# A change to a kernel

A Trainium2 kernel in Tile for eight cores. Each change is traced through the code before it is run; then its result is given, and at the end why.

## The inputs

From the reference program:

~~~python
D_MODEL = 1024
BATCH = 1
SEQ = 1024
DEPTH = 1
MEM_LEN = 256
EXPAND = 2
D_MIX = EXPAND * D_MODEL
GLA_HEADS = 4
GLA_HEAD_K = 128
GLA_HEAD_V = 256
GLA_KEY_WIDTH = GLA_HEADS * GLA_HEAD_K
GLA_VAL_WIDTH = GLA_HEADS * GLA_HEAD_V
GLA_LOWRANK = 16
GLA_GATE_TAU = 16.0
HGRN_HEADS = 4
HGRN_HEAD_DIM = 128
HGRN_WIDTH = HGRN_HEADS * HGRN_HEAD_DIM
LB_FLOOR = 1e-30
XATTN_HEADS = 4
XATTN_HEAD_DIM = 128
XATTN_WIDTH = XATTN_HEADS * XATTN_HEAD_DIM
SPLIT_SIZES = (GLA_KEY_WIDTH, GLA_KEY_WIDTH, GLA_VAL_WIDTH, GLA_LOWRANK,
               HGRN_WIDTH, HGRN_WIDTH, HGRN_WIDTH,
               XATTN_WIDTH,
               D_MIX)
D_IN_PROJ = 6160
CHUNK = 16
NORM_EPS = 1e-6
kernel_name = "hybrid_gla_hgrn2_memxattn_parallel_heads"
_drawn_inputs = setup_float32
def setup_float32(seed: int = 0) -> dict:
    key = jax.random.key(0)
    ks = jax.random.split(key, 14)
    f32 = jnp.float32
    nrm = lambda k, shape, scale: (jax.random.normal(k, shape, f32) * scale).astype(f32)
    return {
        "x": nrm(ks[0], (BATCH, SEQ, D_MODEL), 1.0),
        "mem": nrm(ks[1], (BATCH, MEM_LEN, D_MODEL), 1.0),
        "norm_w": 1.0 + nrm(ks[2], (DEPTH, D_MODEL), 0.1),
        "w_in": nrm(ks[3], (DEPTH, D_MODEL, D_IN_PROJ), D_MODEL ** -0.5),
        "gla_w_gate_up": nrm(ks[4], (DEPTH, GLA_LOWRANK, GLA_KEY_WIDTH), GLA_LOWRANK ** -0.5),
        "gla_b_gate": nrm(ks[5], (DEPTH, GLA_KEY_WIDTH), 0.1),
        "gla_norm_w": 1.0 + nrm(ks[6], (DEPTH, GLA_HEAD_V), 0.1),
        "hgrn_lower_bounds": nrm(ks[7], (DEPTH, HGRN_WIDTH), 0.5),
        "hgrn_norm_w": 1.0 + nrm(ks[8], (DEPTH, HGRN_HEAD_DIM), 0.1),
        "mem_norm_w": 1.0 + nrm(ks[9], (DEPTH, D_MODEL), 0.1),
        "w_mem_kv": nrm(ks[10], (DEPTH, D_MODEL, 2 * XATTN_WIDTH), D_MODEL ** -0.5),
        "xattn_norm_w": 1.0 + nrm(ks[11], (DEPTH, XATTN_HEAD_DIM), 0.1),
        "w_out": nrm(ks[12], (DEPTH, D_MIX, D_MODEL), D_MIX ** -0.5),
        "final_norm_w": 1.0 + nrm(ks[13], (D_MODEL,), 0.1),
    }
def setup_float32(seed=0):
    import zlib
    import numpy as np
    out = dict(_drawn_inputs(seed))
    spreads = {}
    factors = {'gla_b_gate': 3.395}
    for name, (base, spread) in spreads.items():
        noise = np.random.default_rng([zlib.crc32(name.encode()), seed]).standard_normal(out[name].shape)
        drawn = base * np.exp(spread * noise) if base else spread * noise
        out[name] = __import__('jax').numpy.asarray(drawn.astype(out[name].dtype))
    for name, factor in factors.items():
        out[name] = (out[name] * factor).astype(out[name].dtype)
    return out
def setup_inputs():
    return {k: jnp.asarray(v).astype(jnp.bfloat16) for k, v in setup_float32(0).items()}
~~~

## The kernel

This version passes the check below. Parts that the changes do not touch are left out, as marked.

~~~python
import math
import concourse.bass as bass
from concourse import mybir
from concourse.kernels.custom_comms.operand import DstId, remote_transfer
from concourse.libnrt import PhysicalAddress, get_dma_mask_from_physical, logical_to_physical_core_id
BF = mybir.dt.bfloat16
F32 = mybir.dt.float32
AF = mybir.ActivationFunctionType
OP = mybir.AluOpType
EPS = 1e-6
LN_FLOOR = math.log(1e-30)
QSCALE = 128 ** -0.5
BIG = 1e30
SILU_MIN = -40.0
# ... lines 15 to 21 stand in the diff
    def __init__(self, tc, ins, outs):
        self.tc, self.nc, self.ins, self.outs = tc, tc.nc, ins, outs
    def consts(self, pool):
        nc = self.nc
        self.ident = pool.tile([128, 128], BF, name="ident")
        nc.gpsimd.memset(self.ident[:], 0.0)
        nc.gpsimd.affine_select(out=self.ident[:], in_=self.ident[:], pattern=[[-1, 128]], compare_op=OP.not_equal,
                                fill=1.0, base=0, channel_multiplier=1)
        self.eps = pool.tile([128, 1], F32, name="eps")
        nc.gpsimd.memset(self.eps[:], EPS)
        self.lnq = pool.tile([128, 1], F32, name="lnq")
        nc.gpsimd.memset(self.lnq[:], math.log(QSCALE))
        self.ones = pool.tile([128, 128], BF, name="ones")
        nc.gpsimd.memset(self.ones[:], 1.0)
        self.zeros = pool.tile([128, 512], F32, name="zeros")
        nc.gpsimd.memset(self.zeros[:], 0.0)
        self.mask = pool.tile([128, 128], mybir.dt.int16, name="mask")
# ... lines 39 to 86 stand in the diff
        nc = self.nc
        a = scr.tile([128, 512], F32, name="sp_a")
        nc.scalar.activation(a[:], z, AF.Abs)
        nc.scalar.activation(a[:], a[:], AF.Exp, scale=-1.0)
        l = scr.tile([128, 512], F32, name="sp_l")
        nc.scalar.activation(l[:], a[:], AF.Ln, bias=1.0)
        return l
    def silu(self, one, scr, g, w, name):
        nc = self.nc
        gs = scr.tile([128, 512], BF, name="si_g")
        nc.vector.tensor_scalar(gs[:], g[:], SILU_MIN, None, OP.max)
        e = scr.tile([128, 512], F32, name="si_e")
        nc.scalar.activation(e[:], gs[:], AF.Exp, scale=-1.0)
        nc.scalar.activation(e[:], e[:], AF.Ln, bias=1.0)
        sg = scr.tile([128, 512], BF, name="si_s")
        nc.scalar.activation(sg[:], e[:], AF.Exp, scale=-1.0)
        out = one.tile([128, 512], BF, name=name)
        nc.vector.scalar_tensor_tensor(out[:], gs[:], w, sg[:], OP.mult, OP.mult)
        return out
    def head_out(self, psum, scr, os, sgs, half, blk0, dv):
        nc = self.nc
        ssq = psum.tile([128, 512], F32, name="at")
        for b, o in enumerate(os):
            sq = scr.tile([128, 512], BF, name="ho_sq")
            nc.scalar.activation(sq[:], o[:], AF.Square)
            nc.tensor.matmul(ssq[:], lhsT=self.ones[:], rhs=sq[:], start=b == 0, stop=b == len(os) - 1)
        rs = scr.tile([128, 512], F32, name="ho_rs")
        nc.scalar.activation(rs[:], ssq[:], AF.Ln, bias=self.eps[:], scale=1.0 / dv)
        nc.scalar.activation(rs[:], rs[:], AF.Exp, scale=-0.5)
# ... lines 116 to 128 stand in the diff
    with tc.sbuf_pool(name="g1", bufs=1) as one, tc.sbuf_pool(name="g2", bufs=2) as two, \
            tc.psum_pool(name="gtp", bufs=2) as ptp, tc.psum_pool(name="gpj", bufs=4) as ppj, \
            tc.psum_pool(name="gat", bufs=2) as pat:
        wv = one.tile([128, NK, 272], BF, name="wv")
        nc.sync.dma_start(out=wv[:, :, 256:272], in_=kk.wslice(C_LR, 16))
        nc.sync.dma_start(out=wv[:, :, 0:256], in_=kk.wslice(C_GV + head * 256, 256))
        wup = one.tile([17, 128], BF, name="wup")
        nc.sync.dma_start(out=wup[0:16, :], in_=ins["gla_w_gate_up"][0, :, bass.ds(head * 128, 128)])
        nc.sync.dma_start(out=wup[16:17, :], in_=ins["gla_b_gate"][0:1, bass.ds(head * 128, 128)])
        wg = kk.load_w(one, C_G + head * 256, 256, "wg")
        wk = kk.load_w(one, C_GK + head * 128, 128, "wk")
        wq = kk.load_w(one, C_GQ + head * 128, 128, "wq")
        kk.load_wout()
        vsb = one.tile([128, 8, 256], BF, name="vsb")
        lrs = one.tile([128, 8, 16], BF, name="lrs")
        lrT = one.tile([17, S], BF, name="lrT")
        nc.vector.memset(lrT[:], 1.0)
# ... lines 146 to 153 stand in the diff
                nc.vector.tensor_copy(lrs[:, i, :], pv[:, 256:272])
                nc.scalar.copy(vsb[:, i, :], pv[:, 0:256])
        def z_stage(half):
            lp = ptp.tile([16, 4, 128], BF, name="tp")
            for n in range(4):
                nc.tensor.transpose(lp[:, n, :], lrs[:, half * 4 + n, :], kk.ident[:])
            nc.vector.tensor_copy(lrT[0:16, half * 512 : half * 512 + 512], lp[:].rearrange("p n s -> p (n s)"))
            z = pat.tile([128, 512], F32, name="at")
            nc.tensor.matmul(z[:], lhsT=wup[:], rhs=lrT[:, half * 512 : half * 512 + 512], start=True, stop=True)
            l = kk.softplus_tail(two, z[:])
            lf = two.tile([128, 512], F32, name="lf")
            nc.vector.scalar_tensor_tensor(lf[:], z[:], 0.0, l[:], OP.min, OP.subtract)
            c = one.tile([128, 4, 128], F32, name=f"c{half}")
            cf = c[:].rearrange("p n s -> p (n s)")
            nc.vector.tensor_tensor_scan(cf, lf[:], kk.zeros[:], 0.0 if half == 0 else cs[0][:, 3, 127:128], OP.add, OP.add)
            cs.append(c)
            d = two.tile([128, 4, 128], F32, name="d")
            nc.vector.tensor_tensor(d[:], c[:], c[:, :, 63:64].to_broadcast([128, 4, 128]), OP.subtract)
            df = d[:].rearrange("p n s -> p (n s)")
            eq = one.tile([128, 512], F32, name=f"eq{half}")
            nc.scalar.activation(eq[:], df, AF.Exp, bias=kk.lnq[:], scale=1.0 / 16)
            ek = one.tile([128, 512], F32, name=f"ek{half}")
            nc.scalar.activation(ek[:], df, AF.Exp, scale=-1.0 / 16)
            nc.vector.tensor_copy(pall[:, 1 + half * 4 : 5 + half * 4], c[:, :, 63])
            g = one.tile([128, 4], F32, name=f"g{half}")
            nc.vector.tensor_tensor(g[:], pall[:, 1 + half * 4 : 5 + half * 4], pall[:, half * 4 : 4 + half * 4], OP.subtract)
            nc.scalar.activation(g[:], g[:], AF.Exp, scale=1.0 / 16)
# ... lines 181 to 187 stand in the diff
            nc.vector.scalar_tensor_tensor(kt[:].rearrange("p n s -> p (n s)"), eks[half][:], BIG, kp[:], OP.min, OP.mult)
            qp = kk.proj(ppj, wq, half)
            qt = one.tile([128, 4, 128], BF, name=f"qt{half}")
            nc.vector.scalar_tensor_tensor(qt[:].rearrange("p n s -> p (n s)"), eqs[half][:], BIG, qp[:], OP.min, OP.mult)
            kts.append(kt), qts.append(qt)
        def scores(half):
            kt, qt = kts[half], qts[half]
            tp = ptp.tile([128, 4, 128], BF, name="tp")
            for n in range(4):
                nc.tensor.transpose(tp[:, n, :], kt[:, n, :], kk.ident[:])
            kT = one.tile([128, 4, 128], BF, name=f"kT{half}")
            nc.scalar.copy(kT[:], tp[:])
            kTs.append(kT)
            at = pat.tile([128, 512], F32, name="at")
            for n in range(4):
                nc.tensor.matmul(at[:, n * 128 : n * 128 + 128], lhsT=kt[:, n, :], rhs=qt[:, n, :], start=True, stop=True)
            a = one.tile([128, 4, 128], BF, name=f"a{half}")
            nc.gpsimd.memset(a[:], 0.0)
            nc.vector.copy_predicated(a[:], kk.mask[:].unsqueeze(1).to_broadcast([128, 4, 128]),
                                      at[:].rearrange("p (n s) -> p n s", n=4))
            As.append(a)
        state = [None]
        def values(half):
            qt, a, kT = qts[half], As[half], kTs[half]
            os = [ppj.tile([128, 512], F32, name="pj") for _ in range(2)]
            for n in range(4):
                ch = half * 4 + n
                u = state[0]
                if u is not None:
                    sb = two.tile([128, 256], BF, name="sb")
                    nc.scalar.activation(sb[:], u[:], AF.Copy, scale=gs[half][:, n : n + 1])
                for b in range(2):
                    o = os[b][:, n * 128 : n * 128 + 128]
                    nc.tensor.matmul(o, lhsT=vsb[:, ch, b * 128 : b * 128 + 128], rhs=a[:, n, :],
                                     start=True, stop=u is None)
                    if u is not None:
                        nc.tensor.matmul(o, lhsT=sb[:, b * 128 : b * 128 + 128], rhs=qt[:, n, :], start=False, stop=True)
                if ch < 7:
                    kv = pat.tile([128, 512], F32, name="at")
                    nc.tensor.matmul(kv[:, 0:256], lhsT=kT[:, n, :], rhs=vsb[:, ch, :], start=True, stop=True)
                    u2 = two.tile([128, 256], F32, name="u")
                    if u is None:
                        nc.vector.tensor_copy(u2[:], kv[:, 0:256])
                    else:
                        nc.vector.scalar_tensor_tensor(u2[:], u[:], gs[half][:, n : n + 1], kv[:, 0:256], OP.mult, OP.add)
                    state[0] = u2
# ... lines 234 to 245 stand in the diff
        qk(1)
        scores(1)
        gate(1, 1)
        values(1)
def hx_role(kk, head):
    tc, nc, ins = kk.tc, kk.nc, kk.ins
# ... lines 252 to 257 stand in the diff
            nc.sync.dma_start(out=ms[:], in_=ins["mem"][0, i * 128 : (i + 1) * 128, :])
            mss.append(ms)
        wmk = one.tile([128, NK, 256], BF, name="wmk")
# ... lines 261 to 293 stand in the diff
        kis = []
        for I in (1, 2):
            t = one.tile([128, 4, 4, 32], BF, name=f"ki{I}")
            nc.gpsimd.memset(t[:], 0.0)
            kis.append(t)
        c = one.tile([128, 1 + S], F32, name="c")
        nc.vector.memset(c[:, 0:1], 0.0)
        st, sgh, sgx, pTs = [], [], [], []
# ... lines 302 to 307 stand in the diff
            nc.scalar.copy(vsb[:, half * 4 : half * 4 + 4, :], pv[:].rearrange("p (n v) -> p n v", n=4))
        def z_stage(half):
            zp = kk.proj(ppj, whf, half)
            z = two.tile([128, 512], F32, name="z")
            nc.vector.tensor_scalar(z[:], zp[:], LN_FLOOR, None, OP.max)
            l = kk.softplus_tail(two, z[:])
            lf = two.tile([128, 512], F32, name="lf")
# ... lines 315 to 317 left out
            nc.vector.tensor_tensor_scan(cf, lf[:], kk.zeros[:], c[:, c0 : c0 + 1], OP.add, OP.add)
# ... lines 319 to 321 left out
            pb = c3[:, :, 15:16].to_broadcast([128, 16, 32])
            d = two.tile([128, 16, 32], F32, name="d")
            nc.vector.tensor_tensor(d[:], c3, pb, OP.subtract)
            eq = one.tile([128, 512], F32, name=f"eq{half}")
            nc.scalar.activation(eq[:], d[:].rearrange("p n s -> p (n s)"), AF.Exp)
            nc.gpsimd.tensor_tensor(z[:], z[:], c[:, c0 : c0 + 512], OP.add)
            du = two.tile([128, 16, 32], F32, name="du")
# ... lines 329 to 331 left out
            nc.scalar.activation(ktf, du[:].rearrange("p n s -> p (n s)"), AF.Exp, scale=-1.0)
# ... lines 333 to 335 left out
            nc.gpsimd.tensor_tensor(F[:], p4[:, :, 1:4].unsqueeze(3).to_broadcast([128, 4, 3, 4]),
                                    p4.unsqueeze(2).to_broadcast([128, 4, 3, 4]), OP.subtract)
            Ff = F[:].rearrange("p n i j -> p (n i j)")
            nc.gpsimd.tensor_scalar(Ff, Ff, 0.0, None, OP.min)
            nc.scalar.activation(Ff, Ff, AF.Exp)
            fq = one.tile([128, 4, 4], F32, name=f"fq{half}")
            prev = pall[:, half * 16 : half * 16 + 16].rearrange("p (n j) -> p n j", n=4)[:, :, 0:1]
            nc.vector.tensor_tensor(fq[:], p4, prev.to_broadcast([128, 4, 4]), OP.subtract)
            nc.scalar.activation(fq[:], fq[:], AF.Exp)
            st.append((kt, eq, F, fq))
        def x_scores(half):
            qp = kk.proj(ppj, wxq, half)
            xq = two.tile([128, 512], BF, name="xq")
            nc.scalar.copy(xq[:], qp[:])
            mx = two.tile([128, 4], F32, name="mx")
            sm = two.tile([128, 4], F32, name="sm")
            pr = two.tile([128, 4, 256], BF, name="pr")
            for m in range(2):
                sc = pat.tile([128, 2, 256], F32, name="at")
                for n in range(2):
                    nn = m * 2 + n
                    nc.tensor.matmul(sc[:, n, :], lhsT=xq[:, nn * 128 : nn * 128 + 128], rhs=mkT[:], start=True, stop=True)
                mm = mx[:, m * 2 : m * 2 + 2]
                nc.vector.tensor_reduce(mm, sc[:], mybir.AxisListType.X, OP.max)
                nc.vector.tensor_scalar(mm, mm, -QSCALE, None, OP.mult)
                for n in range(2):
                    nn = m * 2 + n
                    nc.scalar.activation(pr[:, nn, :], sc[:, n, :], AF.Exp, bias=mx[:, nn : nn + 1], scale=QSCALE,
                                         accum_out=sm[:, nn : nn + 1])
            nc.vector.reciprocal(sm[:], sm[:])
            for n in range(4):
                nc.vector.tensor_scalar(pr[:, n, :], pr[:, n, :], sm[:, n : n + 1], None, OP.mult)
            return pr
        def x_values(half, pr):
            pT = two.tile([128, 2, 4, 128], BF, name="pT")
            for j in range(2):
                tp = ptp.tile([128, 4, 128], BF, name="tp")
                for n in range(4):
                    nc.tensor.transpose(tp[:, n, :], pr[:, n, j * 128 : j * 128 + 128], kk.ident[:])
                nc.scalar.copy(pT[:, j], tp[:])
            o = ppj.tile([128, 512], F32, name="pj")
            for j in range(2):
                nc.tensor.matmul(o[:], lhsT=mv[:, j, :], rhs=pT[:, j].rearrange("p n s -> p (n s)"), start=j == 0, stop=j == 1)
            kk.head_out(pat, two, [o], [sgx[half]], half, 1, 128)
        state = [None]
        def hq_stage(half):
            kt, eq, F, fq = st[half]
            qp = kk.proj(ppj, whq, half)
            qt = two.tile([128, 4, 4, 32], BF, name="qt")
            nc.vector.scalar_tensor_tensor(qt[:].rearrange("p n j s -> p (n j s)"), eq[:], BIG, qp[:], OP.min, OP.mult)
            qs = two.tile([128, 4, 4, 32], BF, name="qs")
            nc.vector.tensor_tensor(qs[:].rearrange("p n j s -> p (n j) s"), qt[:].rearrange("p n j s -> p (n j) s"),
                                    fq[:].rearrange("p n j -> p (n j)").unsqueeze(2).to_broadcast([128, 16, 32]), OP.mult)
            return qt, qs
        def hgrn(half, qt, qs):
            kt, eq, F, fq = st[half]
            k3 = two.tile([128, 4, 4, 32], BF, name="k3")
            kI = [kt, kis[0], kis[1], k3]
            for I in (3, 2, 1):
                w = I + 1
                nc.vector.tensor_tensor(kI[I][:, :, 0:w, :], kt[:, :, 0:w, :],
                                        F[:, :, I - 1, 0:w].unsqueeze(3).to_broadcast([128, 4, w, 32]), OP.mult)
            tp = ptp.tile([128, 4, 128], BF, name="tp")
            for n in range(4):
                nc.tensor.transpose(tp[:, n, :], k3[:, n].rearrange("p j s -> p (j s)"), kk.ident[:])
            kT = two.tile([128, 4, 128], BF, name="kT")
            nc.scalar.copy(kT[:], tp[:])
            at = pat.tile([128, 512], F32, name="at")
            for n in range(4):
                for I in range(4):
                    nc.tensor.matmul(at[:, n * 128 + I * 32 : n * 128 + I * 32 + 32],
# ... lines 407 to 409 left out
            nc.vector.copy_predicated(a[:], kk.mask[:].unsqueeze(1).to_broadcast([128, 4, 128]),
                                      at[:].rearrange("p (n s) -> p n s", n=4))
            o = ppj.tile([128, 512], F32, name="pj")
            for n in range(4):
# ... lines 414 to 416 left out
                nc.tensor.matmul(on, lhsT=vsb[:, ch, :], rhs=a[:, n, :], start=True, stop=u is None)
                if u is not None:
                    ub = two.tile([128, 128], BF, name="ub")
                    nc.scalar.copy(ub[:], u[:])
                    nc.tensor.matmul(on, lhsT=ub[:], rhs=qs[:, n].rearrange("p j s -> p (j s)"), start=False, stop=True)
                if ch < 7:
                    kv = pat.tile([128, 512], F32, name="at")
                    nc.tensor.matmul(kv[:, 0:128], lhsT=kT[:, n, :], rhs=vsb[:, ch, :], start=True, stop=True)
                    u2 = two.tile([128, 128], F32, name="u")
                    if u is None:
                        nc.vector.tensor_copy(u2[:], kv[:, 0:128])
                    else:
                        nc.vector.scalar_tensor_tensor(u2[:], u[:], fq[:, n, 3:4], kv[:, 0:128], OP.mult, OP.add)
# ... lines 430 to 485 stand in the diff
                nc.sync.dma_start(out=wo[:, 4:8, b, :],
                                  in_=w[1024 + b * 512 : 1536 + b * 512, bass.ds(cb, 512)].rearrange("(r p) d -> p r d", p=128))
            for j in range(2):
# ... lines 489 to 545 stand in the diff
~~~

## The check

Each version is built for the chip and then run in the instruction-level simulator with its race detector on. The run must end, and the outputs must be finite and agree with the reference within bounds. A version can fail by a data race, a semaphore race, a deadlock, NaN or inf, wrong values, a read of memory that it has not written, or a refusal by the build. The simulator fills memory that was never written with NaN and refuses most reads of bytes that still belong to an earlier tile. Tile gives a tile its slot at its first write; tiles of one tag take their slots in the order in which the code first writes them, while other ready work may be reordered; a deadlock over slots is found when the kernel is built. The race detector takes semaphore waits and drains, with what follows from them, as order. Queue order serves between TensorE's matmuls and transposes, except in the row-tile case below; on another engine it does not order a compute instruction's write after an earlier compute instruction's read, whatever the distance. It also counts as data races, when nothing orders them, two engines on one PSUM bank and 32-partition quadrant, reads included; two matmuls from different row tiles of one tiling mode into one bank and quadrant; and two Pool instructions in which different Q7 cores both read or both write the same 16 partitions, the cores being counted from each operand's start partition. A wait on an engine's compute instruction covers its earlier compute instructions. Most reads of SBUF or PSUM bytes last written under another tensor's name are refused, padding included.

## Change 1, to the kernel above

~~~diff
--- before.py
+++ after.py
@@ -15,7 +15,6 @@
 GROUPS = [list(range(8))]
 S, D, NK = 1024, 1024, 8
 C_GQ, C_GK, C_GV, C_LR, C_HQ, C_HF, C_HI, C_XQ, C_G = 0, 512, 1024, 2048, 2064, 2576, 3088, 3600, 4112
-V_N, V_M, V_G, V_H, V_X = 0, 8, 16, 18, 19
 def input_shard_spec():
     return {}
 class K:
@@ -39,48 +38,60 @@
         nc.gpsimd.memset(self.mask[:], 1)
         nc.gpsimd.affine_select(out=self.mask[:], in_=self.mask[:], pattern=[[1, 128]], compare_op=OP.is_ge,
                                 fill=0.0, base=0, channel_multiplier=-1)
-    def load_vectors(self, pool, psum):
-        nc, ins = self.nc, self.ins
-        rows = pool.tile([20, 128], BF, name="vrows")
-        for name, at, n in (("norm_w", V_N, 8), ("mem_norm_w", V_M, 8), ("gla_norm_w", V_G, 2),
-                            ("hgrn_norm_w", V_H, 1), ("xattn_norm_w", V_X, 1)):
-            nc.scalar.dma_start(out=rows[at : at + n, :], in_=ins[name][0].rearrange("(k p) -> k p", p=128))
-        tp = psum.tile([128, 20], BF, name="tv")
-        nc.tensor.transpose(tp[:], rows[:], self.ident[0:20, 0:20])
-        self.vec = pool.tile([128, 20], F32, name="vec")
-        nc.vector.tensor_copy(self.vec[:], tp[:])
+    def load_vectors(self, pool, psum, rows, into, at):
+        nc = self.nc
+        n = rows.shape[0]
+        tp = psum.tile([128, 16], BF, name="tp")
+        nc.tensor.transpose(tp[:, 0:n], rows[:], self.ident[0:n, 0:n])
+        nc.vector.tensor_copy(into[:, at : at + n], tp[:, 0:n])
     def wslice(self, col, n):
         return self.ins["w_in"][0, :, bass.ds(col, n)].rearrange("(k p) c -> p k c", p=128)
     def load_w(self, pool, col, n, name):
         t = pool.tile([128, NK, n], BF, name=name)
         self.nc.sync.dma_start(out=t[:], in_=self.wslice(col, n))
         return t
-    def norm_rows(self, x_sb, scr, small):
-        nc = self.nc
-        ss = small.tile([128, 2], F32, name="ss")
-        junk = scr.tile([128, D], BF, name="junk")
-        nc.scalar.activation(junk[:, 0:512], x_sb[:, 0:512], AF.Square, accum_out=ss[:, 0:1])
-        nc.vector.scalar_tensor_tensor(junk[:, 512:D], x_sb[:, 512:D], 1.0, x_sb[:, 512:D], OP.mult, OP.mult,
-                                       accum_out=ss[:, 1:2])
-        rs = small.tile([128, 1], F32, name="rs")
-        nc.vector.tensor_tensor(rs[:], ss[:, 0:1], ss[:, 1:2], OP.add)
-        nc.scalar.activation(rs[:], rs[:], AF.Ln, bias=self.eps[:], scale=1.0 / D)
-        nc.scalar.activation(rs[:], rs[:], AF.Exp, scale=-0.5)
-        h = scr.tile([128, D], BF, name="h_sb")
-        nc.vector.tensor_scalar(h[:], x_sb[:], rs[:], None, OP.mult)
+    def norm_rows(self, x_sb, split, part=None, eng=None):
+        nc, scr = self.nc, self.sx
+        junk = scr.tile([128, D], BF, name="junk")[:]
+        rs = scr.tile([128, 1], F32, name="rs")[:]
+        if split:
+            ss = scr.tile([128, 2], F32, name="ss")
+            nc.scalar.activation(junk[:, 0:512], x_sb[:, 0:512], AF.Square, accum_out=ss[:, 0:1])
+            nc.vector.scalar_tensor_tensor(junk[:, 512:D], x_sb[:, 512:D], 1.0, x_sb[:, 512:D], OP.mult, OP.mult,
+                                           accum_out=ss[:, 1:2])
+            nc.vector.tensor_tensor(rs, ss[:, 0:1], ss[:, 1:2], OP.add)
+        else:
+            nc.scalar.activation(junk, x_sb, AF.Square, accum_out=rs)
+        nc.scalar.activation(rs, rs, AF.Ln, bias=self.eps[:], scale=1.0 / D)
+        nc.scalar.activation(rs, rs, AF.Exp, scale=-0.5)
+        src = x_sb if part is None else part
+        h = scr.tile([128, D], BF, name="h_sb")[:, 0 : src.shape[1]]
+        (eng or nc.vector).tensor_scalar(h, src, rs, None, OP.mult)
         return h
-    def transpose_rows(self, tp, h, k0, n):
-        for k in range(n):
-            self.nc.tensor.transpose(tp[:, k, :], h[:, (k0 + k) * 128 : (k0 + k + 1) * 128], self.ident[:])
+    def transposed(self, psum, h, vec, dst, eng=None):
+        nc = self.nc
+        for j in range(2):
+            tp = psum.tile([128, 4, 128], BF, name="tp")
+            for k in range(4):
+                nc.tensor.transpose(tp[:, k, :], h[:, (j * 4 + k) * 128 : (j * 4 + k + 1) * 128], self.ident[:])
+            nc.vector.tensor_tensor(dst[:, j * 4 : j * 4 + 4, :], tp[:],
+                                    vec[:, j * 4 : j * 4 + 4].unsqueeze(2).to_broadcast([128, 4, 128]), OP.mult)
+    def x_tile(self, psum, i):
+        self.transposed(psum, self.norm_rows(self.xt[i][:], i == 0, eng=self.nc.vector if i == 0 else self.nc.gpsimd), self.vecn,
+                        self.hT0[:, :, i * 128 : (i + 1) * 128])
     def h_rhs(self, k, half):
-        return self.hT[k // 4][:, half * 4 : half * 4 + 4, k % 4, :]
+        if half == 0:
+            return self.hT0[:, k, :].rearrange("p (r s) -> p r s", r=4)
+        return self.hT1[:, k // 4 * 4 : k // 4 * 4 + 4, k % 4, :]
     def h_lhsT(self, k, i):
-        return self.hT[k // 4][:, i, k % 4, :]
+        if i < 4:
+            return self.hT0[:, k, i * 128 : (i + 1) * 128]
+        return self.hT1[:, k // 4 * 4 + i - 4, k % 4, :]
     def proj(self, psum, w, half, name="pj"):
         nc = self.nc
         p = psum.tile([128, 512], F32, name=name)
         for k in range(NK):
-            nc.tensor.matmul(p[:].rearrange("c (n s) -> c n s", n=4), lhsT=w[:, k, :], rhs=self.h_rhs(k, half),
+            nc.tensor.matmul(p[:].rearrange("c (r s) -> c r s", r=4), lhsT=w[:, k, :], rhs=self.h_rhs(k, half),
                              start=k == 0, stop=k == NK - 1)
         return p
     def softplus_tail(self, scr, z):
@@ -116,13 +127,13 @@
         for b, (o, sg) in enumerate(zip(os, sgs)):
             t = scr.tile([128, 512], BF, name="ho_t")
             nc.vector.tensor_tensor(t[:], o[:], rs[:], OP.mult)
-            mine = self.mine[half]
-            nc.vector.tensor_tensor(mine[:, 0:4, blk0 + b, :], t[:].rearrange("p (n s) -> p n s", n=4),
-                                    sg[:].rearrange("p (n s) -> p n s", n=4), OP.mult)
-            nc.gpsimd.tensor_copy(mine[:, 4:8, blk0 + b, :], mine[:, 0:4, blk0 + b, :])
+            nc.vector.tensor_tensor(self.mine[half][:].rearrange("p (h n) b s -> p h n b s", h=2)[:, :, :, blk0 + b, :],
+                                    t[:].rearrange("p (n s) -> p n s", n=4).unsqueeze(1).to_broadcast([128, 2, 4, 128]),
+                                    sg[:].rearrange("p (n s) -> p n s", n=4).unsqueeze(1).to_broadcast([128, 2, 4, 128]), OP.mult)
     def send_mix(self, half):
-        self.inc[half] = self.a2a.remote_dma_broadcast_einops(
-            self.every[half][:], self.mine[half][:].rearrange("p r b s -> p r (b s)"), remote_sem=self.a2a.sems[half],
+        sem = self.cc.sems[1 + half]
+        self.inc[half] = self.cc.remote_dma_broadcast_einops(
+            self.every[half][:], self.mine[half][:].rearrange("p r b s -> p r (b s)"), remote_sem=sem,
             rearrange="R p S f -> S p R f")
 def gla_role(kk, head):
     tc, nc, ins = kk.tc, kk.nc, kk.ins
@@ -146,8 +157,13 @@
         pall = one.tile([128, 9], F32, name="pall")
         nc.vector.memset(pall[:], 0.0)
         cs, eqs, eks, gs, sgs, qts, kts, As, kTs = [], [], [], [], [[], []], [], [], [], []
+        rows = one.tile([2, 128], BF, name="vrows")
+        nc.scalar.dma_start(out=rows[:], in_=ins["gla_norm_w"][0].rearrange("(k p) -> k p", p=128))
+        vec = one.tile([128, 2], F32, name="vec")
         def v_stage(half):
             for i in range(half * 4, half * 4 + 4):
+                if 0 < i < 4:
+                    kk.x_tile(ptp, i)
                 pv = ppj.tile([128, 512], F32, name="pj")
                 for k in range(NK):
                     nc.tensor.matmul(pv[:, 0:272], lhsT=kk.h_lhsT(k, i), rhs=wv[:, k, :], start=k == 0, stop=k == NK - 1)
@@ -181,7 +197,7 @@
             eqs.append(eq), eks.append(ek), gs.append(g)
         def gate(half, b):
             gp = kk.proj(ppj, wg[:, :, b * 128 : b * 128 + 128], half)
-            sgs[half].append(kk.silu(one, two, gp, kk.vec[:, V_G + b : V_G + b + 1], f"sg{half}{b}"))
+            sgs[half].append(kk.silu(one, two, gp, vec[:, b : b + 1], f"sg{half}{b}"))
         def qk(half):
             kp = kk.proj(ppj, wk, half)
             kt = one.tile([128, 4, 128], BF, name=f"kt{half}")
@@ -234,12 +250,13 @@
             kk.head_out(pat, two, os, sgs[half], half, 0, 256)
             kk.send_mix(half)
         v_stage(0)
+        kk.load_vectors(one, ptp, rows, vec, 0)
         z_stage(0)
         gate(0, 0)
         gate(0, 1)
-        qk(0)
         v_stage(1)
         z_stage(1)
+        qk(0)
         scores(0)
         gate(1, 0)
         values(0)
@@ -252,6 +269,9 @@
     with tc.sbuf_pool(name="h1", bufs=1) as one, tc.sbuf_pool(name="h2", bufs=2) as two, \
             tc.psum_pool(name="htp", bufs=2) as ptp, tc.psum_pool(name="hpj", bufs=4) as ppj, \
             tc.psum_pool(name="hat", bufs=2) as pat:
+        whi = kk.load_w(one, C_HI + head * 128, 128, "whi")
+        whf = kk.load_w(one, C_HF + head * 128, 128, "whf")
+        wxq = kk.load_w(one, C_XQ + head * 128, 128, "wxq")
         mss = []
         for i in range(2):
             ms = one.tile([128, D], BF, name=f"ms{i}")
@@ -261,33 +281,31 @@
         for j in range(2):
             nc.sync.dma_start(out=wmk[:, :, j * 128 : j * 128 + 128],
                               in_=ins["w_mem_kv"][0, :, bass.ds(j * 512 + head * 128, 128)].rearrange("(k p) c -> p k c", p=128))
-        whf = kk.load_w(one, C_HF + head * 128, 128, "whf")
-        whi = kk.load_w(one, C_HI + head * 128, 128, "whi")
-        wxq = kk.load_w(one, C_XQ + head * 128, 128, "wxq")
-        whg = kk.load_w(one, C_G + 1024 + head * 128, 128, "whg")
         whq = kk.load_w(one, C_HQ + head * 128, 128, "whq")
         wxg = kk.load_w(one, C_G + 1536 + head * 128, 128, "wxg")
+        whg = kk.load_w(one, C_G + 1024 + head * 128, 128, "whg")
         kk.load_wout()
+        rows = one.tile([10, 128], BF, name="vrows")
+        for name, at, n in (("mem_norm_w", 0, 8), ("hgrn_norm_w", 8, 1), ("xattn_norm_w", 9, 1)):
+            nc.scalar.dma_start(out=rows[at : at + n, :], in_=ins[name][0].rearrange("(k p) -> k p", p=128))
+        vec = one.tile([128, 10], F32, name="vec")
         mT = one.tile([128, NK, 256], BF, name="mT")
-        for i in range(2):
-            h = kk.norm_rows(mss[i], two, two)
-            for kh in range(2):
-                tp = ptp.tile([128, 4, 128], BF, name="tp")
-                kk.transpose_rows(tp, h, kh * 4, 4)
-                nc.vector.tensor_tensor(mT[:, kh * 4 : kh * 4 + 4, i * 128 : (i + 1) * 128], tp[:],
-                                        kk.vec[:, V_M + kh * 4 : V_M + kh * 4 + 4].unsqueeze(2).to_broadcast([128, 4, 128]), OP.mult)
         mkT = one.tile([128, 256], BF, name="mkT")
         mv = one.tile([128, 2, 128], BF, name="mv")
-        pm = ppj.tile([128, 512], F32, name="pj")
-        for k in range(NK):
-            nc.tensor.matmul(pm[:, 0:256], lhsT=wmk[:, k, 0:128], rhs=mT[:, k, :], start=k == 0, stop=k == NK - 1)
-        nc.vector.tensor_copy(mkT[:], pm[:, 0:256])
-        pm = ppj.tile([128, 512], F32, name="pj")
-        for j in range(2):
+        def memory():
+            kk.load_vectors(one, ptp, rows, vec, 0)
+            for i in range(2):
+                kk.transposed(ptp, kk.norm_rows(mss[i][:], False, eng=nc.gpsimd), vec, mT[:, :, i * 128 : (i + 1) * 128])
+            pm = ppj.tile([128, 512], F32, name="pj")
             for k in range(NK):
-                nc.tensor.matmul(pm[:, j * 128 : j * 128 + 128], lhsT=mT[:, k, j * 128 : j * 128 + 128],
-                                 rhs=wmk[:, k, 128:256], start=k == 0, stop=k == NK - 1)
-        nc.vector.tensor_copy(mv[:], pm[:, 0:256].rearrange("p (a b) -> p a b", a=2))
+                nc.tensor.matmul(pm[:, 0:256], lhsT=wmk[:, k, 0:128], rhs=mT[:, k, :], start=k == 0, stop=k == NK - 1)
+            nc.vector.tensor_copy(mkT[:], pm[:, 0:256])
+            pm = ppj.tile([128, 512], F32, name="pj")
+            for j in range(2):
+                for k in range(NK):
+                    nc.tensor.matmul(pm[:, j * 128 : j * 128 + 128], lhsT=mT[:, k, j * 128 : j * 128 + 128],
+                                     rhs=wmk[:, k, 128:256], start=k == 0, stop=k == NK - 1)
+            nc.vector.tensor_copy(mv[:], pm[:, 0:256].rearrange("p (a b) -> p a b", a=2))
         vsb = one.tile([128, 8, 128], BF, name="vsb")
         pall = one.tile([128, 33], F32, name="pall")
         nc.vector.memset(pall[:], 0.0)
@@ -302,6 +320,8 @@
         def v_stage(half):
             pv = ppj.tile([128, 512], F32, name="pj")
             for n in range(4):
+                if half == 0 and n > 0:
+                    kk.x_tile(ptp, n)
                 for k in range(NK):
                     nc.tensor.matmul(pv[:, n * 128 : n * 128 + 128], lhsT=kk.h_lhsT(k, half * 4 + n), rhs=whi[:, k, :],
                                      start=k == 0, stop=k == NK - 1)
@@ -430,56 +450,63 @@
                     state[0] = u2
             kk.head_out(pat, two, [o], [sgh[half]], half, 0, 128)
         def gates(w, col, half, name, into):
-            into.append(kk.silu(one, two, kk.proj(ppj, w, half), kk.vec[:, col : col + 1], name))
-        for half in range(2):
-            z_stage(half)
-            v_stage(half)
-            pr = x_scores(half)
-            gates(wxg, V_X, half, f"xsg{half}", sgx)
-            q = hq_stage(half)
-            x_values(half, pr)
-            gates(whg, V_H, half, f"hsg{half}", sgh)
-            hgrn(half, *q)
-            kk.send_mix(half)
+            into.append(kk.silu(one, two, kk.proj(ppj, w, half), vec[:, col : col + 1], name))
+        v_stage(0)
+        z_stage(0)
+        memory()
+        pr = x_scores(0)
+        z_stage(1)
+        gates(wxg, 9, 0, "xsg0", sgx)
+        q = hq_stage(0)
+        x_values(0, pr)
+        gates(whg, 8, 0, "hsg0", sgh)
+        hgrn(0, *q)
+        kk.send_mix(0)
+        pr = x_scores(1)
+        v_stage(1)
+        q = hq_stage(1)
+        gates(whg, 8, 1, "hsg1", sgh)
+        hgrn(1, *q)
+        gates(wxg, 9, 1, "xsg1", sgx)
+        x_values(1, pr)
+        kk.send_mix(1)
 def kernel(tc, ins, outs):
     nc = tc.nc
     kk = K(tc, ins, outs)
     pid = nc.partition_id()
     head = pid % 4
     cb = (pid // 4) * 512
-    with tc.sbuf_pool(name="base", bufs=1) as base:
+    with tc.sbuf_pool(name="base", bufs=1) as base, tc.sbuf_pool(name="sx", bufs=2) as kk.sx:
         xi = base.tile([128, D], BF, name="xi")
-        nc.sync.dma_start(out=xi[:], in_=ins["x"][0, bass.ds(pid * 128, 128), :])
+        nc.sync.dma_start(out=xi[:], in_=ins["x"][0, bass.ds(head * 128 + 512, 128), :])
+        xh = base.tile([128, 512], BF, name="xh")
+        nc.sync.dma_start(out=xh[:], in_=ins["x"][0, bass.ds(head * 128 + 512, 128), bass.ds(cb, 512)])
+        hrows = base.tile([4, 128], BF, name="hrows")
+        nc.sync.dma_start(out=hrows[:], in_=ins["norm_w"][0, bass.ds(cb, 512)].rearrange("(k p) -> k p", p=128))
+        vrows = base.tile([8, 128], BF, name="nrows")
+        nc.scalar.dma_start(out=vrows[:], in_=ins["norm_w"][0].rearrange("(k p) -> k p", p=128))
+        kk.xt = [base.tile([128, D], BF, name=f"xt{i}") for i in range(4)]
+        for i in range(4):
+            nc.scalar.dma_start(out=kk.xt[i][:], in_=ins["x"][0, i * 128 : (i + 1) * 128, :])
         nc.scalar.preload_act_table_set("natural_log_exp_and_others")
         kk.consts(base)
-        kk.hT = [base.tile([128, 8, 4, 128], BF, name=f"hT{j}") for j in range(2)]
+        kk.hT0 = base.tile([128, NK, 512], BF, name="hT0")
+        kk.hT1 = base.tile([128, 8, 4, 128], BF, name="hT1")
         kk.mine = [base.tile([128, 8, 2, 128], BF, name=f"mine{j}") for j in range(2)]
         kk.every = [base.tile([128, 8, 256], BF, name=f"every{j}") for j in range(2)]
+        kk.vecn = base.tile([128, 8], F32, name="vecn")
         kk.inc = [0, 0]
-        own = [base.tile([128, 4, 128], BF, name=f"own{j}") for j in range(2)]
+        own = base.tile([128, 4, 128], BF, name="own")
+        vech = base.tile([128, 4], F32, name="vech")
         wo = base.tile([128, 8, 2, 512], BF, name="wo")
         xo = [base.tile([128, 512], BF, name=f"xo{j}") for j in range(2)]
         fw = base.tile([128, 512], BF, name="fw")
         yb = [base.tile([128, 514], BF, name=f"yb{j}") for j in range(2)]
         gath = [base.tile([128, 8, 514], BF, name=f"gath{j}") for j in range(2)]
         fin = [base.tile([128, 4, D], BF, name=f"fin{j}") for j in range(2)]
-        with tc.psum_pool(name="px", bufs=1) as px, tc.sbuf_pool(name="sx", bufs=1) as sx:
-            kk.load_vectors(base, px)
-            h = kk.norm_rows(xi, sx, sx)
-            for j in range(2):
-                tp = px.tile([128, 4, 128], BF, name=f"tx{j}")
-                kk.transpose_rows(tp, h, j * 4, 4)
-                nc.vector.tensor_tensor(own[j][:], tp[:],
-                                        kk.vec[:, j * 4 : j * 4 + 4].unsqueeze(2).to_broadcast([128, 4, 128]), OP.mult)
-        with tc.collective(replica_groups=GROUPS, shared_outs=[t[:] for t in kk.hT], sems=2) as cc:
-            incs = [cc.remote_dma_broadcast_einops(kk.hT[j][:].rearrange("p r k s -> p r (k s)"),
-                                                   own[j][:].rearrange("p k s -> p (k s)"), remote_sem=cc.sems[j],
-                                                   repeat="R p f -> S p R f") for j in range(2)]
-            for j in range(2):
-                cc.wait_inc(cc.sems[j], incs[j], acquire=[kk.hT[j][:]])
         def load_wout():
             w = ins["w_out"][0]
-            nc.vector.tensor_copy(wo[0:1, :, :, 0:1], kk.hT[1][0:1, :, 0:2, 0:1])
+            nc.vector.tensor_copy(wo[0:1, :, :, 0:1], kk.hT1[0:1, :, 0:2, 0:1])
             for b in range(2):
                 nc.sync.dma_start(out=wo[:, 0:4, b, :], in_=w[0:1024, bass.ds(cb, 512)].rearrange("(r b p) d -> p b r d", b=2, p=128)[:, b])
             for b in range(2):
@@ -489,57 +516,77 @@
                 nc.sync.dma_start(out=xo[j][:], in_=ins["x"][0, bass.ds((pid % 4) * 128 + j * 512, 128), bass.ds(cb, 512)])
             nc.sync.dma_start(out=fw[:], in_=ins["final_norm_w"][bass.ds(cb, 512)].unsqueeze(0).to_broadcast([128, 512]))
         kk.load_wout = load_wout
-        with tc.collective(replica_groups=GROUPS, shared_outs=[t[:] for t in kk.every], sems=2) as kk.a2a:
+        def gather(cc, j):
+            for arm in tc.SwitchCoreId([mybir.EngineType.Pool], n=128):
+                lg = arm.logical
+                rank = lg % 8
+                node = arm.node_id_4 & 1 if hasattr(arm, "node_id_4") else 0
+                phys0 = logical_to_physical_core_id(lg - rank, node, trn_type="TRN2")
+                pa = PhysicalAddress.from_phys(phys0)
+                masks = [get_dma_mask_from_physical(logical_to_physical_core_id(lg - rank + r, node, trn_type="TRN2"), phys0)
+                         for r in range(8)]
+                sem = cc.sems[3 + j]
+                cc.remote_dma_fused([remote_transfer(dst_ids=[DstId(rid=pa.rid, pnc=pa.pnc)], dma_engine_mask=masks[rank],
+                                                     remote_sem=sem.sem, src=yb[j][:], dst=gath[j][:, rank, :])])
+                if rank == 0:
+                    cc.wait_inc(sem, sum(bin(m).count("1") for m in masks), acquire=[gath[j][:]])
+        def finish_rows(fo, j):
+            g = gath[j]
+            sv = fo.tile([128, 8], F32, name="sv")
+            nc.vector.tensor_tensor(sv[:], g[:, :, 512], g[:, :, 513], OP.add)
+            rs = fo.tile([128, 4], F32, name="rs")
+            nc.vector.tensor_tensor(rs[:], sv[:, 0:4], sv[:, 4:8], OP.add)
+            nc.scalar.activation(rs[:], rs[:], AF.Ln, bias=kk.eps[:], scale=1.0 / D)
+            nc.scalar.activation(rs[:], rs[:], AF.Exp, scale=-0.5)
+            for t in range(4):
+                dst = fin[j][:, t].rearrange("p (h f) -> p h f", h=2)
+                src = g[:].rearrange("p (h t) f -> p t h f", h=2)[:, t, :, 0:512]
+                if t < 3:
+                    nc.vector.tensor_scalar(dst, src, rs[:, t : t + 1], None, OP.mult)
+                else:
+                    nc.scalar.activation(dst, src, AF.Copy, scale=rs[:, t : t + 1])
+            for t in range(2):
+                (nc.sync, nc.scalar)[t].dma_start(out=outs[0][0, j * 512 + t * 256 : j * 512 + t * 256 + 256].rearrange("(t p) d -> p t d", p=128),
+                                                  in_=fin[j][:, t * 2 : t * 2 + 2, :])
+        with tc.collective(replica_groups=GROUPS, shared_outs=[kk.hT1[:]] + [t[:] for t in kk.every] + [t[:] for t in gath],
+                           sems=5) as kk.cc:
+            cc = kk.cc
+            with tc.psum_pool(name="px", bufs=2) as px:
+                kk.load_vectors(base, px, vrows, kk.vecn, 0)
+                kk.x_tile(px, 0)
+                kk.load_vectors(base, px, hrows, vech, 0)
+                h = kk.norm_rows(xi[:], True, xh[:])
+                tp = px.tile([128, 4, 128], BF, name="tp")
+                for k in range(4):
+                    nc.tensor.transpose(tp[:, k, :], h[:, k * 128 : (k + 1) * 128], kk.ident[:])
+                nc.vector.tensor_tensor(own[:], tp[:], vech[:].unsqueeze(2).to_broadcast([128, 4, 128]), OP.mult)
+            inc = cc.remote_dma_broadcast_einops(kk.hT1[:].rearrange("p r k s -> p r (k s)"), own[:].rearrange("p k s -> p (k s)"),
+                                                 remote_sem=cc.sems[0], repeat="R p f -> S p R f")
+            cc.wait_inc(cc.sems[0], inc, acquire=[kk.hT1[:]])
             with tc.If(pid < 4) as cmp:
                 gla_role(kk, head)
             with cmp.Else():
                 hx_role(kk, head)
             for j in range(2):
-                kk.a2a.wait_inc(kk.a2a.sems[j], kk.inc[j], acquire=[kk.every[j][:]])
-        with tc.psum_pool(name="po", bufs=2) as po, tc.sbuf_pool(name="fo", bufs=2) as fo:
-            with tc.collective(replica_groups=GROUPS, shared_outs=[t[:] for t in gath], sems=2) as cc:
+                cc.wait_inc(cc.sems[1 + j], kk.inc[j], acquire=[kk.every[j][:]])
+            with tc.psum_pool(name="po", bufs=2) as po, tc.sbuf_pool(name="fo", bufs=2) as fo:
+                ps = []
                 for j in range(2):
                     p = po.tile([128, 512], F32, name="po")
                     for e in range(16):
                         r, b = e // 2, e % 2
                         nc.tensor.matmul(p[:], lhsT=kk.every[j][:, r, b * 128 : b * 128 + 128], rhs=wo[:, r, b, :],
                                          start=e == 0, stop=e == 15)
+                    ps.append(p)
+                for j in range(2):
                     y = fo.tile([128, 512], F32, name="y")
-                    nc.vector.tensor_tensor(y[:], p[:], xo[j][:], OP.add)
+                    nc.vector.tensor_tensor(y[:], ps[j][:], xo[j][:], OP.add)
                     junk = fo.tile([128, 512], BF, name="junk")
                     ss = fo.tile([128, 1], F32, name="ss")
                     nc.scalar.activation(junk[:], y[:], AF.Square, accum_out=ss[:])
+                    nc.vector.tensor_tensor(yb[j][:, 0:512], y[:], fw[:], OP.mult)
                     nc.vector.tensor_copy(yb[j][:, 512:513], ss[:])
                     nc.vector.tensor_tensor(yb[j][:, 513:514], ss[:], yb[j][:, 512:513], OP.subtract)
-                    nc.vector.tensor_tensor(yb[j][:, 0:512], y[:], fw[:], OP.mult)
-                    for arm in tc.SwitchCoreId([mybir.EngineType.Pool], n=128):
-                        lg = arm.logical
-                        rank = lg % 8
-                        node = arm.node_id_4 & 1 if hasattr(arm, "node_id_4") else 0
-                        phys0 = logical_to_physical_core_id(lg - rank, node, trn_type="TRN2")
-                        pa = PhysicalAddress.from_phys(phys0)
-                        masks = [get_dma_mask_from_physical(logical_to_physical_core_id(lg - rank + r, node, trn_type="TRN2"), phys0)
-                                 for r in range(8)]
-                        cc.remote_dma_fused([remote_transfer(dst_ids=[DstId(rid=pa.rid, pnc=pa.pnc)], dma_engine_mask=masks[rank],
-                                                             remote_sem=cc.sems[j].sem, src=yb[j][:], dst=gath[j][:, rank, :])])
-                        if rank == 0:
-                            cc.wait_inc(cc.sems[j], sum(bin(m).count("1") for m in masks), acquire=[gath[j][:]])
-            with tc.If(pid == 0):
-                for j in range(2):
-                    g = gath[j]
-                    sv = fo.tile([128, 8], F32, name="sv")
-                    nc.vector.tensor_tensor(sv[:], g[:, :, 512], g[:, :, 513], OP.add)
-                    rs = fo.tile([128, 4], F32, name="rs")
-                    nc.vector.tensor_tensor(rs[:], sv[:, 0:4], sv[:, 4:8], OP.add)
-                    nc.scalar.activation(rs[:], rs[:], AF.Ln, bias=kk.eps[:], scale=1.0 / D)
-                    nc.scalar.activation(rs[:], rs[:], AF.Exp, scale=-0.5)
-                    for t in range(4):
-                        dst = fin[j][:, t].rearrange("p (h f) -> p h f", h=2)
-                        src = g[:].rearrange("p (h t) f -> p t h f", h=2)[:, t, :, 0:512]
-                        if t % 2 == 0:
-                            nc.vector.tensor_scalar(dst, src, rs[:, t : t + 1], None, OP.mult)
-                        else:
-                            nc.scalar.activation(dst, src, AF.Copy, scale=rs[:, t : t + 1])
-                    for t in range(2):
-                        nc.sync.dma_start(out=outs[0][0, j * 512 + t * 256 : j * 512 + t * 256 + 256].rearrange("(t p) d -> p t d", p=128),
-                                          in_=fin[j][:, t * 2 : t * 2 + 2, :])
+                    gather(cc, j)
+                    with tc.If(pid == 0):
+                        finish_rows(fo, j)
~~~

### Trace

1. Hunks in order.
- `V_N...` constants go. `load_vectors` becomes one transpose per vector group, on tag "tp".
- `norm_rows` draws from the outer pool `sx` (bufs 2: junk, rs, ss, h_sb) and has a non-split form and an engine choice. `transposed`, `x_tile`, `hT0` and `hT1` are new; `h_rhs` and `h_lhsT` are rewritten.
- `head_out` writes both halves of `mine` with one DVE instruction, and the Pool copy goes. `send_mix` uses `cc.sems[1 + half]`.
- gla: own `vec`, x tiles 1 to 3 inside `v_stage(0)`, `qk(0)` after `z_stage(1)`.
- hx: weight loads reordered, `memory()`, new stage order.
- `kernel`: every core normalises the first half of x itself; only the second half is exchanged. One collective with five semaphores; `gather` and `finish_rows` run inside it.

2. Vector loads. `rows` has n = 2, 4, 8 or 10, and `tp[:, 0:n]` holds bf16. Does an odd-count transpose clobber a neighbour? The Trainium skill's PSUM page says a 2-byte transpose writes pairs of slots as aligned words; all four counts are even and start at column 0. The copy reads only 0:n. In hx, rows 0:8, 8:9 and 9:10 are each filled by a DMA before the transpose of ten. Columns 8 and 9 are what `gates(whg, 8, ...)` and `gates(wxg, 9, ...)` take, and `memory()` comes before both. In gla, `load_vectors` precedes `gate(0, 0)`. Nothing reads `vec` unwritten.

3. `norm_rows`. Split: ACT writes ss 0:1, DVE writes ss 1:2, DVE adds into rs. Non-split: `accum_out=rs` writes rs, then Ln and Exp work on it in place. With `part=xh[:]`, src is [128, 512] and h is cut to 512; the caller reads k = 0..3, so 0:512. The sum of squares still covers all of `xi`. The Pool form `tensor_scalar(h, src, rs, ...)` touches only SBUF, and all operands start at partition 0, so each Q7 core keeps its own 16 partitions.

4. `sx` slots. The h_sb order is x_tile(0), xi, then x_tile(1) on slot 0, x_tile(2) on slot 1, x_tile(3) on slot 0. Each h is consumed by PE transposes issued immediately after its write in code order, so every release precedes the next need. hx adds two more in `memory()` with the same pattern. Can the If and Else both drawing from one outer pool block? Each branch's tiles have all their readers in that branch, so no release depends on a later write.

5. hT0 coverage. x_tile(0) writes columns 0:128 before the If. gla's v_stage(0) runs i = 0 without x_tile, then i = 1, 2, 3 each with x_tile(i) before `h_lhsT(k, i)`. hx does the same with n. The first `proj(..., 0)` is in z_stage(0), after all four tiles, in both roles. The transposed pair writes k = 0..3 and 4..7, filling all eight.

6. hT1 indices. Core r sends x rows 512 + (r % 4)·128 and k range (r // 4)·4 onward into slot r. `h_lhsT` for i = 5, k = 6 reads `hT1[:, 4 + 1, 2, :]`: core 5, row tile 1 of the second half, feature block 4 + 2 = 6. That agrees. `h_rhs(6, 1)` takes slots 4:8, k 2. `vech` comes from `norm_w` at cb, matching that feature half.

7. PSUM. px uses two banks and closes before the roles; the roles use 2 + 4 + 2 = 8. In hx's v_stage, `pv` stays open while transposes run. Does a transpose clear its written-bits? The PSUM page confines clearing to the bank that is written, and "tp" has other banks. Each n group in `pv` also ends before the next starts. The row groups of small transposes all begin at partition 0, so no second row tile appears there.

8. `head_out`. Output is [128, 2, 4, 128] inside `mine`, inputs broadcast over the first free dimension. Three free dimensions: does the instruction accept them? The DVE operand page gives `s3s3d3_tt` three 3-D patterns, and the kernel's `kI[I][:, :, 0:w, :]` multiply is also three-deep. Values: slots 0:4 and 4:8 both receive the product, as before. gla fills blocks 0 and 1; hx fills 0 and 1 from hgrn and x_values before each `send_mix`.

9. hx order. z_stage(1) now precedes hq_stage(0). Its scan starts from `c[:, c0 : c0 + 1]`, left by half 0. `st[0]` must survive: eq and fq are named per half. The allocations of kt and F fall in left-out lines; there are only two halves, so two slots or per-half names would both suffice, but those lines are not printed. Second half: `v_stage(1)` precedes hgrn(1), and `pr` of half 1 lives alongside at most one earlier pr. The state u alternates between two slots. At half 1, sgx[1] is appended just before x_values(1) and sgh[1] before hgrn(1).

10. gla order. z_stage(1) uses `cs[0]` and its own eq, ek and g names; qk(0) then reads eqs[0] and eks[0] from bufs-1 tiles with per-half names. kts[0] is appended before scores(0). Lists stay in half order.

11. Semaphores. Index 0 serves hT1, 1 and 2 the mix, 3 and 4 the gathers: five, each with one wait of its full count. Can an increment for gather 0 meet the wait of gather 1? No, the semaphores differ. The receiving buffers hT1, every and gath are all in `shared_outs` and nothing reads them before their acquire: `load_wout` reads `hT1[0:1, :, 0:2, 0:1]` after its wait, in the roles.

12. Progress. Core 0 sends its j = 0 rows, waits for everyone's, runs `finish_rows(fo, 0)`, then sends j = 1. The other cores have no `wait_inc` in `gather`, and their sends depend on `every`, which both roles have already sent. The Pool wait for hT1 sits before x_tile(1)'s Pool work, but every core's `own` needs only x_tile(0)'s neighbours on ACT, DVE and PE. No cycle forms.

13. The tail. The two `po` banks are both held until y reads them. fo tags y, junk, ss, sv and rs are each written twice, for two slots. `finish_rows` previously ran after the collective closed; now it reads gath straight after the arm's `wait_inc(..., acquire=[gath[j][:]])` on core 0. That acquire names gath as its written operand, so the DVE reads follow it. t = 0..2 on DVE and t = 3 on ACT fill fin; the DMA of 2:4 depends on both. yb columns 0:512, 512 and 513 are all written before the send.

14. Space. The base tiles come to roughly 103 KiB with sx about 8 KiB more; most of that stood already, and the roles gain little.

15. Weighing: no printed line yields a fault. The riskiest new access is core 0's read of `g[:, :, 512]` inside the open collective, after an acquire within a switch arm; the `acquire=[gath[j][:]]` line closes it. Next is the use of `sx` in both branches. The forecast is a pass, with residual doubt about those two and the unprinted kt and F lines.

Verdict before the run: it passes the check (chance of passing: 77 in 100).

### Result

The version was refused by the build.

~~~text
ValueError: Not enough space for pool "h2" with 59.625 kb per partition, max_allocated=0 in MemoryType.SB. There was 53.21875 kb per partition left
Pool allocated at kernel.py:314
~~~

## Trying a fix

The message says that `h2` wants 59.625 kb per partition and finds 53.21875 left, so 6.40625 are missing. The printed tags of `two` in `hx_role`, with `softplus_tail`, `silu` and `head_out`, sum to 29.8125 kb, twice 59.625. Moving `junk`, `h_sb`, `ss` and `rs` out of `h2` saved 8.125, but `sx` now holds the same 8.125 open across the roles. `base` gained `xt` (8), `xh` (1) and two row tiles (0.5) and lost 1 on `own`. Step 14 counted no role pool. The repair has to free 6.40625 kb while `h2` is open. `fin` holds 16 kb in `base` although only `finish_rows` touches it, after the role pools close, and it is no shared output. Drawing it from `fo` leaves the roles' buffers and the exchange alone. `g1` and `g2` come to about 80 kb by their printed tiles, so they likely fit.

~~~diff
--- before.py
+++ after.py
@@ -504,5 +504,4 @@
         yb = [base.tile([128, 514], BF, name=f"yb{j}") for j in range(2)]
         gath = [base.tile([128, 8, 514], BF, name=f"gath{j}") for j in range(2)]
-        fin = [base.tile([128, 4, D], BF, name=f"fin{j}") for j in range(2)]
         def load_wout():
             w = ins["w_out"][0]
@@ -533,4 +532,5 @@
         def finish_rows(fo, j):
             g = gath[j]
+            fin = fo.tile([128, 4, D], BF, name="fin")
             sv = fo.tile([128, 8], F32, name="sv")
             nc.vector.tensor_tensor(sv[:], g[:, :, 512], g[:, :, 513], OP.add)
@@ -540,5 +540,5 @@
             nc.scalar.activation(rs[:], rs[:], AF.Exp, scale=-0.5)
             for t in range(4):
-                dst = fin[j][:, t].rearrange("p (h f) -> p h f", h=2)
+                dst = fin[:, t].rearrange("p (h f) -> p h f", h=2)
                 src = g[:].rearrange("p (h t) f -> p t h f", h=2)[:, t, :, 0:512]
                 if t < 3:
@@ -548,5 +548,5 @@
             for t in range(2):
                 (nc.sync, nc.scalar)[t].dma_start(out=outs[0][0, j * 512 + t * 256 : j * 512 + t * 256 + 256].rearrange("(t p) d -> p t d", p=128),
-                                                  in_=fin[j][:, t * 2 : t * 2 + 2, :])
+                                                  in_=fin[:, t * 2 : t * 2 + 2, :])
         with tc.collective(replica_groups=GROUPS, shared_outs=[kk.hT1[:]] + [t[:] for t in kk.every] + [t[:] for t in gath],
                            sems=5) as kk.cc:
~~~

Sixteen kb leave `base`, so `h2` should find 69.21875 and keep about 9.6 spare. In the tail `fo` grows by 16 kb to about 22, where the role pools are already closed. `fin` takes one of two slots per half, is written whole by its four instructions before the two DMAs read it, and is drawn inside the If as `sv` and `rs` are. The main risk is a second fault in the reordered stages or the open collective, which the build never reached. Chance of passing: 74 in 100.

The patched version passed the check.

The run confirms that `fin` in `fo` lets the pools fit and that the stages behind the build pass the check; the patched version was not run on a chip. The patch cures the shortage, adds no order and gives up nothing, since each half keeps its own slot. "twice 59.625" is the wrong way round: 59.625 is twice 29.8125. The count for `base` omits the old row tile and `vec`, 352 bytes, which it lost, and the new `vecn` and `vech`, 64 bytes, which it gained.

## Why change 1 failed

A pool, when opened, must fit in what the open ones leave; the message states that rule. In the passing kernel `sx` closed before the roles and no `xt` stood. `base` has grown by 8416 bytes and `h1` by 320, and the scratch moved from `h2` to `sx` cancels out. The net growth is 8736 bytes against a shortage of 6560, so by this arithmetic about 2.1 KiB was spare before.

On a chip. The build refuses this version, so no program exists and nothing reaches a chip.

The trace in hindsight. Step 14 failed. It said "most of that stood already, and the roles gain little" and formed no total. The base is nearer 100.5 than 103 KiB.

The sum could be formed. With 32-byte padding, base plus `sx` is 111232 bytes, the printed `h1` tiles 42624 and `h2` 61056: 214912 in all. The Trainium skill's SBUF page gives about 208 KiB usable, so the printed tiles alone overrun by about 2,000 bytes, before the tiles on unprinted lines. The patched version takes 16384 bytes out of that sum.

Step 12 also speaks of a "Pool wait for hT1". `wait_inc` by default executes nothing and holds no engine; later accesses to the acquired buffer wait for the count. The conclusion on progress does not depend on it. Step 15 ranked two orderings as the chief doubts and left space out; the patched version passed the check with both unchanged. Step 5 places the first `proj(..., 0)` in `z_stage(0)` in both roles, which holds for hx only: gla's `z_stage` calls no `proj`, and its first one for half 0 is in `gate(0, 0)`, still after all four tiles.

To carry over. When a change moves a scratch pool out so that it encloses other pools, or adds tiles to an enclosing pool, add up in bytes every pool open at the deepest point. A tile used only after the inner pools close need not take space while they are open.
